# A change to a kernel

A Trainium2 kernel in raw Bass. Each change is traced through the code before it is run; then its result is given, and at the end why.

## The inputs

From the reference program:

~~~python
D_MODEL = 1024
BATCH = 1
SEQ = 1024
DEPTH = 2
HEAD_DIM = 64
N_RET_HEADS = 6
N_GM_HEADS = 4
N_FOX_HEADS = 6
D_RET = N_RET_HEADS * HEAD_DIM
D_GM = N_GM_HEADS * HEAD_DIM
D_FOX = N_FOX_HEADS * HEAD_DIM
D_MIX = D_RET + D_GM + D_FOX
CHUNK = 128
D_FF = 2816
CONV_W = 3
ROPE_BASE = 10000.0
EPS = 1e-6
NEG_INF = -1e30
SPLIT_SIZES = (D_RET, D_RET, D_RET, D_RET, D_GM, D_GM, D_FOX, D_FOX, D_FOX, N_FOX_HEADS)
D_IN = sum(SPLIT_SIZES)
kernel_name = "hybrid_retention_gmlp_fox_block"
_drawn_inputs = setup_inputs
def setup_inputs(seed: int = 0) -> dict:
    key = jax.random.key(seed)
    ks = jax.random.split(key, 20)
    L, D = DEPTH, D_MODEL
    def nrm(k, shape, s):
        return jax.random.normal(k, shape, jnp.float32) * s
    return {
        "x": nrm(ks[0], (BATCH, SEQ, D), 1.0),
        "c": nrm(ks[1], (BATCH, D), 1.0),
        "ada_w": nrm(ks[2], (L, D, 6 * D), 0.5 * D ** -0.5),
        "ada_b": nrm(ks[3], (L, 6 * D), 0.02),
        "norm1_g": 1.0 + nrm(ks[4], (L, D), 0.02),
        "w_in": nrm(ks[5], (L, D, D_IN), D ** -0.5),
        "ret_norm_g": 1.0 + nrm(ks[6], (L, N_RET_HEADS, HEAD_DIM), 0.02),
        "gm_ln_g": 1.0 + nrm(ks[7], (L, D_GM), 0.02),
        "gm_ln_b": nrm(ks[8], (L, D_GM), 0.02),
        "gm_ws": nrm(ks[9], (L, N_GM_HEADS, CHUNK, CHUNK), CHUNK ** -0.5),
        "gm_bs": 1.0 + nrm(ks[10], (L, N_GM_HEADS, CHUNK), 0.02),
        "fox_qn_g": 1.0 + nrm(ks[11], (L, HEAD_DIM), 0.02),
        "fox_kn_g": 1.0 + nrm(ks[12], (L, HEAD_DIM), 0.02),
        "fox_bf": jax.random.uniform(ks[13], (L, N_FOX_HEADS), jnp.float32, 2.0, 6.0),
        "w_o": nrm(ks[14], (L, D_MIX, D), D_MIX ** -0.5),
        "norm2_g": 1.0 + nrm(ks[15], (L, D), 0.02),
        "w_up": nrm(ks[16], (L, D, 2 * D_FF), D ** -0.5),
        "conv_w": nrm(ks[17], (L, CONV_W, 2 * D_FF), CONV_W ** -0.5),
        "conv_b": nrm(ks[18], (L, 2 * D_FF), 0.02),
        "w_down": nrm(ks[19], (L, D_FF, D), D_FF ** -0.5),
    }
def setup_inputs(seed=0):
    import zlib
    import numpy as np
    out = dict(_drawn_inputs(seed))
    spreads = {}
    factors = {'norm1_g': 6.683,
     'ret_norm_g': 8.0,
     'gm_ln_g': 8.0,
     'gm_ln_b': 8.0,
     'gm_bs': 8.0,
     'fox_qn_g': 8.0,
     'fox_kn_g': 8.0,
     'norm2_g': 6.637,
     'conv_b': 7.145}
    for name, (base, spread) in spreads.items():
        noise = np.random.default_rng([zlib.crc32(name.encode()), seed]).standard_normal(out[name].shape)
        drawn = base * np.exp(spread * noise) if base else spread * noise
        out[name] = __import__('jax').numpy.asarray(drawn.astype(out[name].dtype))
    for name, factor in factors.items():
        out[name] = (out[name] * factor).astype(out[name].dtype)
    return out
~~~

## The kernel

This version passes the check below. Parts that the changes do not touch are left out, as marked.

~~~python
from contextlib import ExitStack
import concourse.bass as bass
from concourse import mybir
import numpy as np
F32 = mybir.dt.float32
F32R = mybir.dt.float32r
BF16 = mybir.dt.bfloat16
ALU = mybir.AluOpType
ACT = mybir.ActivationFunctionType
AX = mybir.AxisListType
P = 128
D = 1024
S = 1024
L = 2
KT = D // P
# ... lines 16 to 23 left out
GROUPS = (6, 5)
EPS = 1e-6
MROW, CROW = 96, 64
C3 = 3 * P
CV = DG + 6
MASK = -1e30
MIX_EARLY = (0, 1, 3, 4, 5, 6)
# ... lines 31 to 39 stand in the diff
            self.start[phase] = at
            at += trips * per_trip.get(phase, 0)
        self.head, at = at, 0
        for phase, trips in self.ROUND:
# ... lines 44 to 58 stand in the diff
        if self.n.get(phase, 0):
            v = v + trip * (self.n[phase] * self.unit)
        return v + (base * self.unit + (self.unit == 1))
def units():
    return [(h, g, j, max(0, j - 4 * g) * P) for h in range(2) for g in range(2) for j in range(4 * g + 4)]
def build(nc, t):
    ctx = ExitStack()
    with ctx:
        base = (nc.sbuf_base + 63) // 64 * 64
        top = [base]
        def at(name, shape, dt, offset):
            return nc.alloc_sbuf_tensor_at(name, shape, dt, offset=offset)
        def put(name, shape, dt=F32):
            size = int(np.prod(shape[1:])) * (2 if dt == BF16 else 4)
            o = top[0]
            top[0] = o + (size + 31) // 32 * 32
            return at(name, shape, dt, o)
        hhi = put("hhi", [P, KT, S], F32R)
        hlo_at = top[0]
        hlo = put("hlo", [P, KT, S], F32R)
        mixr = at("mixr", [P, KT, S], F32, hlo_at)
        WCOL = KT * C3
        whi_at, wlo_at = [], []
        whi, wlo, wraw = [], [], []
# ... lines 83 to 104 left out
        qdec = put("qdec", [P, PAIRS, P])
        kdec = put("kdec", [P, PAIRS, 2])
# ... lines 107 to 113 stand in the diff
        rg = put("rg", [P, PAIRS])
        fg = put("fg", [DH, 2])
# ... lines 116 to 120 left out
        fss = put("fss", [P, 32])
# ... lines 122 to 125 left out
        g_at = top[0]
# ... lines 127 to 130 left out
        e_at = top[0]
# ... lines 132 to 159 left out
        rkT = at("rkT", [P, S], F32, e_at + 28672)
        sil = at("sil", [P, S], F32, e_at + 32768)
# ... lines 162 to 183 stand in the diff
            dict(gm=3, pair=22, wo=4, **updn),
            dict(gm=2, pair=11),
# ... lines 186 to 189 left out
        free = [Tally(sem(f"free{b}"), **n) for b, n in enumerate([
            dict(gm=5, pair=10, wo=4, **updn),
            dict(gm=5, pair=9),
            dict(gm=3, pair=22, wo=4, **updn),
            dict(gm=2, pair=11),
            dict(gm=3, pair=21, **dn),
# ... lines 196 to 199 left out
        w_raw = [Tally(sem("w_raw0"), 16, gm=1, pair=1, wo=2, **blocks),
                 Tally(sem("w_raw1"), 16, gm=1, pair=1, wo=1, **blocks)]
        w_hi = [Tally(sem("w_hi0"), gm=4, pair=4, wo=8, **blocks), Tally(sem("w_hi1"), gm=4, pair=4, wo=4, **blocks)]
        w_lo = [Tally(sem("w_lo0"), gm=4, pair=4, wo=8, **blocks), Tally(sem("w_lo1"), gm=4, pair=4, wo=4, **blocks)]
# ... lines 204 to 216 stand in the diff
        fg_scaled = Tally(sem("fg_scaled"), gm=1)
        prep = Tally(sem("prep"), norm1=9)
# ... lines 219 to 242 left out
        r_sq = Tally(sem("r_sq"), pair=1)
        r_rs = Tally(sem("r_rs"), pair=1)
        r_mix = Tally(sem("r_mix"), pair=2)
        st_half = Tally(sem("st_half"), pair=7)
        mix_in = Tally(sem("mix_in"), 16, last=6)
        y_lin = Tally(sem("y_lin"), upA=2, upB=2)
        y_cv = Tally(sem("y_cv"), upA=2, upB=2)
        y_silu = Tally(sem("y_silu"), upA=1, upB=1)
# ... lines 251 to 261 stand in the diff
            for tally in tallies:
                eng.sem_inc(tally.sem, 1)
        def own(eng):
            eng.sem_inc(passed[eng.engine], 1)
        def banks(lead):
# ... lines 267 to 288 stand in the diff
            for k, name in enumerate(("ident", "ones", "bones", "cos", "sin", "decay", "qdec", "kdec", "cdec")):
                dst = dict(ident=ident, ones=ones, bones=bones, cos=cos, sin=sin, decay=decay, qdec=qdec,
                           kdec=kdec, cdec=cdec)[name]
# ... lines 292 to 303 stand in the diff
                own(sp)
                sp.dma_start(chunk(wraw[0], CV, KT), t["w_gv"][l]).then_inc(w_raw[0].sem, 16)
                sp.wait_ge(full[6].sem, full[6].at(n1))
                own(sp)
                sp.dma_start(chunk(wraw[1], DG, KT), t["w_gu"][l]).then_inc(w_raw[1].sem, 16)
# ... lines 309 to 330 left out
                last = (l, "last")
                sp.wait_ge(full[6].sem, full[6].at(last, 1))
                own(sp)
                sp.wait_ge(mix_out.sem, mix_out.at(last))
                own(sp)
                sp.wait_ge(f_out.sem, f_out.at(last))
# ... lines 337 to 348 stand in the diff
                            sp.wait_ge(full[2 * b].sem, full[2 * b].at(pos))
                            own(sp)
                            sp.wait_ge(full[4 + 2 * b].sem, full[4 + 2 * b].at(pos))
                            own(sp)
                            sp.dma_start(chunk(wraw[b], P, KT), t["w_up"][l, f, b]).then_inc(w_raw[b].sem, 16)
                    def down(pos, n, o, following):
                        for b in range(2):
                            sp.wait_ge(full[2 * b].sem, full[2 * b].at(pos))
                            own(sp)
# ... lines 358 to 371 stand in the diff
                               base=0, pattern=[[-1, P]], channel_multiplier=1).then_inc(mask_set, 1)
            pool.affine_select(out=maskT.ap(), in_=maskT.ap(), compare_op=ALU.is_ge, fill=MASK,
                               base=0, pattern=[[1, P]], channel_multiplier=-1).then_inc(mask_set, 1)
            with pool.Fori(0, L) as l:
                n1 = (l, "norm1")
# ... lines 377 to 423 left out
                def pair(pos, p, last):
# ... lines 425 to 441 left out
                    pool.dma_start(mixd[bass.ds(p, 1)].rearrange("a p s -> p (a s)"), ry.ap()).then_inc(mix_out.sem, 16)
                with pool.Fori(0, PAIRS - 1) as p:
# ... lines 444 to 453 stand in the diff
            own(pool)
            pool.dma_start(t["out"], x.ap()).then_inc(out_done, 16)
            pool.wait_ge(out_done, 16)
        @block.tensor
        def _(pe):
# ... lines 459 to 483 left out
            def norm(pos, acc, sq):
                pe.wait_ge(free[6].sem, free[6].at(pos))
                pe.wait_ge(free[7].sem, free[7].at(pos))
                pe.wait_ge(acc_step.sem, acc_step.at(pos))
                for s in range(2):
                    pe.matmul(ps[:, 6 + s, :], ones.ap(), acc[:, s * HALF:(s + 1) * HALF], start=True, stop=False)
                pe.wait_ge(sq_done.sem, sq_done.at(pos))
                for s in range(2):
                    mm = pe.matmul(ps[:, 6 + s, :], ones.ap(), sq[1][:, s * HALF:(s + 1) * HALF], start=False, stop=True)
                mm.then_inc(full[6].sem, 1)
# ... lines 494 to 496 left out
            with pe.Fori(0, L) as l:
# ... lines 498 to 501 left out
                    pe.wait_ge(h_lo.sem, h_lo.at((l, "norm1"), k + 1))
# ... lines 503 to 544 left out
                    pe.wait_ge(prep.sem, prep.at((l, "norm1"), 9))
# ... lines 546 to 652 left out
                for o in range(KT):
                    lead = 2 * (o % 2)
                    b, c, first, cols = ((0, o, 0, C3), (1, o - 3, 0, C3), (0, o - 6, 4, 2 * P))[o // 3]
                    pe.wait_ge(free[lead].sem, free[lead].at(wo, o // 2))
                    if o % 3 == 0:
                        pe.wait_ge(w_lo[b].sem, w_lo[b].at(wo, first + 4))
                    def ready(k):
                        pe.wait_ge(h_lo.sem, h_lo.at(wo, MIX_ORDER.index(k) + 1))
# ... lines 661 to 675 stand in the diff
                                    features(*w[b], part=(k,), done=(k == KT - 1))
                    def down(pos, n, o, following):
                        for b in range(2):
# ... lines 679 to 686 stand in the diff
        @block.scalar
        def _(act):
            def split_hi(b, pos, pieces, size, k=0, raw=0):
                act.wait_ge(w_raw[b].sem, w_raw[b].at(pos, raw + 1))
                n = size // pieces
                for i in range(pieces):
                    act.copy(whi[b][:, i * n:(i + 1) * n], wraw[b][:, i * n:(i + 1) * n]).then_inc(w_hi[b].sem, 1)
            def norm(pos, shift, before_stats):
                before_stats()
                act.wait_ge(full[6].sem, full[6].at(pos, 1))
                act.activation(rstd.ap(), banks(6), ACT.Ln, scale=1.0 / D, bias=epsc.ap()).then_inc(free[6].sem, 1)
                act.wait_ge(free[6].sem, free[6].at(pos, 1))
                act.activation(rstd.ap(), rstd.ap(), ACT.Exp, scale=-0.5).then_inc(rstd_done.sem, 1)
                for k in range(KT):
                    act.wait_ge(h_full.sem, h_full.at(pos, k + 1))
# ... lines 702 to 710 stand in the diff
                if k >= 2:
                    act.wait_ge(acc_step.sem, k + 1)
# ... lines 713 to 719 stand in the diff
                for i in range(TT):
# ... lines 721 to 741 left out
                def pair(pos, following, last):
                    act.wait_ge(wg_raw.sem, wg_raw.at(pos, 1))
                    act.copy(wghi.ap(), wgraw.ap()).then_inc(wg_hi.sem, 1)
                    act.wait_ge(prep.sem, prep.at((l, "norm1"), 9))
# ... lines 746 to 771 left out
                    for u, (h, g, j, t0) in enumerate(units()):
                        b = 2 + u % 4
                        seen[b] += 1
# ... lines 775 to 792 stand in the diff
                    act.activation(rsq.ap(), banks(0), ACT.Square).then_inc(r_sq.sem, 1)
                    act.copy(ry.ap(), banks(0)).then_inc(free[0].sem, 1)
# ... lines 795 to 800 left out
                wo = (l, "wo")
# ... lines 802 to 807 stand in the diff
                        act.wait_ge(acc_step.sem, acc_step.at(wo, o))
# ... lines 809 to 849 stand in the diff
                n = size // pieces
                for i in range(pieces):
                    dve.wait_ge(w_hi[b].sem, w_hi[b].at(pos, k + i + 1))
                    c = slice(i * n, (i + 1) * n)
                    dve.tensor_tensor(wlo[b][:, c], wraw[b][:, c], whi[b][:, c].bitcast(F32), ALU.subtract)\
                        .then_inc(w_lo[b].sem, 1)
# ... lines 856 to 869 left out
            def add_squares(acc, slot, step_pos, k, sq_pos, n):
                dve.wait_ge(sq_done.sem, sq_done.at(sq_pos, n))
                dve.wait_ge(acc_step.sem, acc_step.at(step_pos, k - 1))
# ... lines 873 to 898 stand in the diff
                dve.wait_ge(acc_step.sem, k + 2)
                dve.tensor_tensor(acc1.ap(), acc1.ap(), sq1[k % 2].ap(), ALU.add).then_inc(acc_step.sem, 1)
            with dve.Fori(0, L) as l:
# ... lines 902 to 909 stand in the diff
                for i in range(TT):
# ... lines 911 to 948 left out
                def pair(pos, p, following, last):
                    dve.wait_ge(wg_hi.sem, wg_hi.at(pos, 1))
                    dve.tensor_tensor(wglo.ap(), wgraw.ap(), wghi[:, :].bitcast(F32), ALU.subtract).then_inc(wg_lo.sem, 1)
                    dve.wait_ge(prep.sem, prep.at((l, "norm1"), 9))
# ... lines 953 to 998 left out
                    for h in range(2):
                        dve.tensor_scalar(kd[:, :, h * DH:(h + 1) * DH], rot[:, :, 2 + h, :],
# ... lines 1001 to 1006 stand in the diff
                        dve.wait_ge(pv_done.sem, pv_done.at(pos, done))
                        bank = 6 + g if h == 0 else g
                        if n:
                            before = (free[6].sem, free[6].at(pos, 2)), (free[7].sem, free[7].at(pos, 1)), \
                                (free[0].sem, free[0].at(pos, 9))
                            dve.wait_ge(*before[n - 1])
                        dve.reciprocal(rden.ap(), ps[DH:P, bank, :]).then_inc(den_inv.sem, 1)
# ... lines 1014 to 1022 stand in the diff
                    for n in range(TT):
                        dve.wait_ge(y_done.sem, y_done.at(pos, max(0, n - 1)))
                        dve.tensor_tensor(qd[n % 2].ap(), rqT[:, n * P:(n + 1) * P], qp, ALU.mult).then_inc(qd_done.sem, 1)
# ... lines 1026 to 1071 left out
                for o in range(KT):
                    lead = 2 * (o % 2)
                    dve.wait_ge(full[lead].sem, full[lead].at(wo, o // 2 + 1))
                    dve.scalar_tensor_tensor(x[:, o, :], banks(lead), mcol[:, 16 + o:17 + o], x[:, o, :], ALU.mult, ALU.add)\
                        .then_inc(free[lead].sem, 1)
                    if o == 4:
# ... lines 1078 to 1108 stand in the diff
                            xo = x[:, bass.ds(2 * o + b, 1), :].rearrange("p a s -> p (a s)")
                            dve.wait_ge(free[4 + 2 * b].sem, free[4 + 2 * b].at(pos))
# ... lines 1111 to 1124 stand in the diff
    inv = f(10000.0) ** (-np.arange(half, dtype=f) / f(half))
    ang = np.arange(S, dtype=f)[:, None] * inv[None, :]
# ... lines 1127 to 1142 left out
def layout(v):
    c = np.ascontiguousarray
    cols = lambda a: c(a.reshape(L, -1, P).transpose(2, 0, 1))
# ... lines 1146 to 1154 left out
    wo = v["w_o"]
# ... lines 1156 to 1159 left out
        mix.append(parts(np.concatenate([qr[:, :, s], kr[:, :, s], vr[:, :, s]], axis=2)))
    mix += [parts(wo[:, :, 0:C3]), parts(wo[:, :, C3:2 * C3])]
# ... lines 1162 to 1171 stand in the diff
        w_gate=c(np.stack([parts(gr[:, :, p * P:(p + 1) * P]) for p in range(PAIRS)], axis=1)),
        w_o2=parts(wo[:, :, 2 * C3:]),
# ... lines 1174 to 1195 left out
~~~

## The check

Each version is built for the chip and then run in the instruction-level simulator with its race detector on. The run must end, and the outputs must be finite and agree with the reference within bounds. A version can fail by a data race, a semaphore race, a deadlock, NaN or inf, wrong values, a read of memory that it has not written, or a refusal by the build. The simulator fills memory that was never written with NaN and refuses most reads of bytes that still belong to an earlier tile.

## Change 1, to the kernel above

~~~diff
--- before.py
+++ after.py
@@ -31,9 +31,11 @@
 MIX_ORDER = (*MIX_EARLY, 7, 2)
 class Tally:
     ORDER = (("norm1", 1), ("gm", 1), ("pair", PAIRS - 1), ("last", 1), ("wo", 1), ("norm2", 1))
-    ROUND = (("upA", GROUPS[0]), ("dnA", KT // 2), ("upB", GROUPS[1]), ("dnB", KT // 2))
-    def __init__(self, sem, unit=1, before=0, **per_trip):
+    ROUND = (("upF", 1), ("upA", GROUPS[0] - 1), ("dnA", KT // 2), ("upB", GROUPS[1]), ("dnB", KT // 2))
+    def __init__(self, sem, unit=1, before=0, rounds=2, **per_trip):
         per_trip.setdefault("last", per_trip.get("pair", 0))
+        per_trip.setdefault("upF", per_trip.get("upA", 0))
+        self.rounds = rounds
         self.sem, self.n, self.unit, self.before = sem, per_trip, unit, before
         self.start, at = {}, 0
         for phase, trips in self.ORDER:
@@ -44,15 +46,15 @@
             self.start[phase] = at
             at += trips * per_trip.get(phase, 0)
         self.round = at
-        self.layer = self.head + 2 * self.round
+        self.layer = self.head + rounds * self.round
     def at(self, pos, k=0):
         l, phase = pos[0], pos[1]
         base = self.start[phase] + k + self.before
         v = l * (self.layer * self.unit)
-        if phase in ("upA", "dnA", "upB", "dnB"):
+        if phase in ("upF", "upA", "dnA", "upB", "dnB"):
             base += self.head
-            if self.round:
-                v = v + pos[2] * (self.round * self.unit)
+            if self.rounds == 2:
+                base += pos[2] * self.round
             trip = pos[3]
         else:
             trip = pos[2] if len(pos) > 2 else 0
@@ -107,7 +109,11 @@
         cdec = put("cdec", [P, PAIRS])
         maskb = put("maskb", [P, S], BF16)
         maskT = put("maskT", [P, P])
-        mod = put("mod", [P, L, 48])
+        dots = put("dots", [P, 48])
+        dot = put("dot", [P, 2])
+        adab = put("adab", [P, L, 48])
+        n1g = put("n1g", [P, L, KT])
+        n2g = put("n2g", [P, L, KT])
         mcol = put("mcol", [P, 48])
         cw = put("cw", [P, FT, 2, 3])
         cb = put("cb", [P, FT, 2])
@@ -162,22 +168,23 @@
         qd = [at(f"qd{i}", [P, P], F32, e_at + 18432 + 512 * i) for i in range(2)]
         end = e_at + 36864
         fmix = at("fmix", [P, S], F32, end)
-        sc = [at(f"sc{i}", [P, 2 * P], F32, end + 4096 + 1024 * i) for i in range(2)]
+        sc = [at(f"sc{i}", [P, 2 * P], F32, o) for i, o in enumerate((e_at + 19456, end + 4096))]
         mrow = at("mrow", [16, P], F32, end + 4096)
-        assert end + 6144 <= nc.sbuf_usable_end, (end + 6144, nc.sbuf_usable_end)
+        assert end + 5120 <= nc.sbuf_usable_end, (end + 5120, nc.sbuf_usable_end)
         condb = at("condb", [P, D], F32, e_at)
-        adat = [at(f"adat{i}", [P, D], F32, e_at + 4096 * (i + 1)) for i in range(8)]
-        adab = at("adab", [P, L, 48], F32, wlo_at[0])
-        n1g = at("n1g", [P, L, KT], F32, wlo_at[0] + 512)
-        n2g = at("n2g", [P, L, KT], F32, wlo_at[0] + 1024)
+        adat = [at(f"adat{i}", [P, D], F32, e_at + 4096 * (i + 1)) for i in range(4)]
+        condo = at("condo", [P, D], F32, g_at)
+        adao = [at(f"adao{i}", [P, D], F32, o) for i, o in enumerate((g_at + 4096, *(e_at + 24576 + 4096 * i for i in range(3))))]
+        condm = at("condm", [P, D], F32, whi_at[0] + 8192)
+        adam = [at(f"adam{i}", [P, D], F32, wlo_at[i] + 4096) for i in range(2)]
         ps = ctx.enter_context(nc.psum_tensor("ps", [P, 8, HALF], F32))
         xs = nc.dram_tensor("xs", [KT, P, S], F32, kind="Internal").ap()
         mixd = nc.dram_tensor("mixd", [KT, P, S], F32, kind="Internal").ap()
         cumd = nc.dram_tensor("cumd", [6, S], F32, kind="Internal").ap()
         def sem(name):
             return ctx.enter_context(nc.semaphore(name))
-        updn = dict(upA=1, upB=1)
-        dn = dict(dnA=1, dnB=1)
+        updn = dict(upF=0, upA=1, upB=1)
+        dn = dict(upF=1, dnA=1, dnB=1)
         full = [Tally(sem(f"full{b}"), **n) for b, n in enumerate([
             dict(gm=5, pair=8, wo=4, **updn),
             dict(gm=5, pair=8),
@@ -204,13 +211,18 @@
         wg_raw = Tally(sem("wg_raw"), 16, pair=1)
         wg_hi = Tally(sem("wg_hi"), pair=1)
         wg_lo = Tally(sem("wg_lo"), pair=1)
-        sq_done = Tally(sem("sq_done"), before=8, wo=8, dnB=2)
-        acc_step = Tally(sem("acc_step"), before=8, wo=8, dnB=2)
+        sq_done = Tally(sem("sq_done"), before=8, rounds=1, wo=8, dnB=2)
+        acc_step = Tally(sem("acc_step"), before=8, rounds=1, wo=8, dnB=2)
         rstd_done = Tally(sem("rstd_done"), norm1=1, norm2=1)
         h_full = Tally(sem("h_full"), norm1=8, norm2=8)
         h_hi = Tally(sem("h_hi"), norm1=8, norm2=8, wo=8)
         h_lo = Tally(sem("h_lo"), norm1=8, norm2=8, wo=8)
-        mod_ready = Tally(sem("mod_ready"), norm1=1)
+        c_in = Tally(sem("c_in"), 16, before=1, wo=1, norm2=1)
+        cond_done = Tally(sem("cond_done"), before=1, wo=1, norm2=1)
+        ada_in = [Tally(sem(f"ada_in{i}"), 16, before=6, wo=6, dnA=int(i < 2), dnB=int(i == 1)) for i in range(4)]
+        ada_dot = Tally(sem("ada_dot"), before=24, wo=24, dnA=2, dnB=1)
+        dot_kept = Tally(sem("dot_kept"), dnA=2, dnB=1)
+        mod_ready = Tally(sem("mod_ready"), norm1=2, wo=2)
         x_saved = Tally(sem("x_saved"), 16, norm1=8)
         x_back = Tally(sem("x_back"), 16, wo=8)
         par_in = Tally(sem("par_in"), 16, norm1=9)
@@ -251,11 +263,9 @@
         g_full = Tally(sem("g_full"), upA=1, upB=1)
         g_hi = Tally(sem("g_hi"), upA=1, upB=1)
         g_lo = Tally(sem("g_lo"), upA=1, upB=1)
-        const_in, x_in, c_in, cond_done = sem("const_in"), sem("x_in"), sem("c_in"), sem("cond_done")
-        ada_in = [sem(f"ada_in{i}") for i in range(4)]
-        ada_dot, mod_fix, once, mask_zero, mask_set, out_done = (
-            sem(n) for n in ("ada_dot", "mod_fix", "once", "mask_zero", "mask_set", "out_done"))
-        NCONST = 11
+        const_in, x_in, once, mask_zero, mask_set, out_done = (
+            sem(n) for n in ("const_in", "x_in", "once", "mask_zero", "mask_set", "out_done"))
+        NCONST = 12
         passed = {e: sem(f"passed_{e.name}") for e in (mybir.EngineType.Pool, mybir.EngineType.SP, mybir.EngineType.PE,
                                                        mybir.EngineType.DVE)}
         def start_at_one(eng, *tallies):
@@ -267,22 +277,22 @@
             return ps[:, lead:lead + 2, :].rearrange("p b c -> p (b c)")
         def chunk(buf, cols, k):
             return buf[:, 0:k * cols].rearrange("p (k c) -> p k c", k=k)
-        def mlp_phases(eng, l, j, up, down, first=None, between=None):
-            if first is not None:
-                first(l, j)
+        def mlp_phases(eng, l, j, up, down, between=None):
             for n, (phase_up, phase_dn) in enumerate((("upA", "dnA"), ("upB", "dnB"))):
                 g = GROUPS[n]
                 if n == 0:
-                    up((l, phase_up, j, 0), n, 0, (l, phase_up, j, 1))
+                    up((l, "upF", j, 0), n, 0, (l, "upA", j, 0))
                 with eng.Fori(1 - n, g - 1) as i:
-                    up((l, phase_up, j, i), n, i, (l, phase_up, j, i + 1))
-                up((l, phase_up, j, g - 1), n, g - 1, (l, phase_dn, j, 0))
-                if between is not None and n == 1:
-                    between(l, j)
+                    up((l, phase_up, j, i + (n - 1)), n, i, (l, phase_up, j, i + n))
+                up((l, phase_up, j, g - 2 + n), n, g - 1, (l, phase_dn, j, 0))
+                if between is not None and n == 1 and j == 1:
+                    between(l)
                 with eng.Fori(0, KT // 2 - 1) as o:
                     down((l, phase_dn, j, o), n, o, (l, phase_dn, j, o + 1))
                 o = KT // 2 - 1
-                down((l, phase_dn, j, o), n, o, (l, "upB", j, 0) if n == 0 else None)
+                down((l, phase_dn, j, o), n, o, (l, "upB", j, 0) if n == 0 else (l, "upF", 1, 0) if j == 0 else None)
+        def ada_tile_of(j, n, o, i):
+            return 12 * j + (2 * o + i if n == 0 else 8 + o)
         block = ctx.enter_context(nc.Block())
         @block.sync
         def _(sp):
@@ -292,12 +302,11 @@
                 sp.dma_start(dst.ap(), t[name]).then_inc(const_in, 16)
             sp.dma_start(n1g.ap(), t["norm1_g"]).then_inc(const_in, 16)
             sp.dma_start(n2g.ap(), t["norm2_g"]).then_inc(const_in, 16)
-            for n in range(48 * L):
+            sp.dma_start(adab.ap(), t["ada_b"]).then_inc(const_in, 16)
+            for n in range(24):
                 if n >= 4:
-                    sp.wait_ge(ada_dot, n - 3)
-                sp.dma_start(adat[n % 4].ap(), t["ada_w"][n // 48, (n % 48) * P:(n % 48 + 1) * P, :])\
-                    .then_inc(ada_in[n % 4], 16)
-            sp.wait_ge(mod_fix, 4)
+                    sp.wait_ge(ada_dot.sem, n - 2)
+                sp.dma_start(adat[n % 4].ap(), t["ada_next"][L - 1, n]).then_inc(ada_in[n % 4].sem, 16)
             with sp.Fori(0, L) as l:
                 n1 = (l, "norm1")
                 sp.wait_ge(full[4].sem, full[4].at(n1))
@@ -337,12 +346,20 @@
                 own(sp)
                 for k in MIX_EARLY:
                     sp.dma_start(mixr[:, k, :], mixd[k]).then_inc(mix_in.sem, 16)
-                sp.wait_ge(full[0].sem, full[0].at(pos, 2))
+                sp.wait_ge(r_mix.sem, r_mix.at(pos))
                 own(sp)
-                sp.dma_start(chunk(wraw[0], 2 * P, KT), t["w_o2"][l]).then_inc(w_raw[0].sem, 16)
+                for n in range(24):
+                    if n >= 4:
+                        sp.wait_ge(ada_dot.sem, ada_dot.at(pos, n - 3))
+                        own(sp)
+                    sp.dma_start(adao[n % 4].ap(), t["ada_rest"][l, n]).then_inc(ada_in[n % 4].sem, 16)
+                    if n == 9:
+                        sp.wait_ge(full[0].sem, full[0].at(pos, 2))
+                        own(sp)
+                        sp.dma_start(chunk(wraw[0], 2 * P, KT), t["w_o2"][l]).then_inc(w_raw[0].sem, 16)
                 sp.wait_ge(full[2].sem, full[2].at((l, "norm2")))
                 own(sp)
-                with sp.Fori(0, 2) as j:
+                for j in range(2):
                     def up(pos, n, i, following):
                         f = j * sum(GROUPS) + n * GROUPS[0] + i
                         for b in range(2):
@@ -358,14 +375,17 @@
                             sp.wait_ge(full[4 + 2 * b].sem, full[4 + 2 * b].at(pos))
                             own(sp)
                             sp.dma_start(chunk(wraw[b], P, GROUPS[n]), t[("w_dnA", "w_dnB")[n]][l, j, 2 * o + b]).then_inc(w_raw[b].sem, 16)
+                        sp.wait_ge(ada_dot.sem, ada_dot.at(pos))
+                        own(sp)
+                        for i in range(n, 2):
+                            sp.dma_start(adam[i].ap(), t["ada_next"][l, ada_tile_of(j, n, o, i)]).then_inc(ada_in[i].sem, 16)
                     mlp_phases(sp, l, j, up, down)
         @block.gpsimd
         def _(pool):
             start_at_one(pool, prep, ws_mask)
             pool.memset(maskb.ap(), 0.0).then_inc(mask_zero, 1)
             pool.memset(maskT.ap(), 0.0).then_inc(mask_zero, 1)
-            pool.dma_start(condb.ap(), t["c"].partition_broadcast(P)).then_inc(c_in, 16)
-            pool.dma_start(adab.ap(), t["ada_b"]).then_inc(c_in, 16)
+            pool.dma_start(condb.ap(), t["c"].partition_broadcast(P)).then_inc(c_in.sem, 16)
             pool.dma_start(x.ap(), t["x"]).then_inc(x_in, 16)
             pool.wait_ge(mask_zero, 2)
             pool.affine_select(out=maskb[:, S - P:S], in_=maskb[:, S - P:S], compare_op=ALU.is_ge, fill=MASK,
@@ -444,10 +464,16 @@
                     pair((l, "pair", p), p, False)
                 pair((l, "last"), PAIRS - 1, True)
                 wo = (l, "wo")
+                pool.wait_ge(full[6].sem, full[6].at(wo))
+                own(pool)
+                pool.dma_start(condo.ap(), t["c"].partition_broadcast(P)).then_inc(c_in.sem, 16)
                 pool.wait_ge(pv_done.sem, pv_done.at(wo))
                 own(pool)
                 for k in range(KT):
                     pool.dma_start(x[:, k, :], xs[k]).then_inc(x_back.sem, 16)
+                pool.wait_ge(full[0].sem, full[0].at(wo, 2))
+                own(pool)
+                pool.dma_start(condm.ap(), t["c"].partition_broadcast(P)).then_inc(c_in.sem, 16)
             end = (L, "norm1")
             pool.wait_ge(free[4].sem, free[4].at(end))
             pool.wait_ge(free[6].sem, free[6].at(end))
@@ -661,15 +687,16 @@
                     features(lead, chunk(whi[b], cols, KT)[:, :, c * P:(c + 1) * P],
                              chunk(wlo[b], cols, KT)[:, :, c * P:(c + 1) * P], hhi, hlo, MIX_ORDER, ready if o == 0 else None)
                 norm((l, "norm2"), acc2, sq2)
-                with pe.Fori(0, 2) as j:
+                for j in range(2):
                     def up(pos, n, i, following):
-                        w = [(2 * b, chunk(whi[b], P, KT), chunk(wlo[b], P, KT), hhi, hlo, range(KT)) for b in range(2)]
+                        lead = 4 if pos[1] == "upF" else 0
+                        w = [(lead + 2 * b, chunk(whi[b], P, KT), chunk(wlo[b], P, KT), hhi, hlo, range(KT)) for b in range(2)]
                         for b in range(2):
                             pe.wait_ge(w_lo[b].sem, w_lo[b].at(pos, 1))
-                            pe.wait_ge(free[2 * b].sem, free[2 * b].at(pos))
-                            if not (n == 0 and isinstance(i, int) and i == 0):
+                            pe.wait_ge(free[lead + 2 * b].sem, free[lead + 2 * b].at(pos))
+                            if lead == 0:
                                 features(*w[b])
-                        if n == 0 and isinstance(i, int) and i == 0:
+                        if lead:
                             for k in range(KT):
                                 pe.wait_ge(h_lo.sem, h_lo.at((l, "norm2"), k + 1))
                                 for b in range(2):
@@ -679,8 +706,7 @@
                             pe.wait_ge(w_lo[b].sem, w_lo[b].at(pos, 1))
                             pe.wait_ge(free[4 + 2 * b].sem, free[4 + 2 * b].at(pos))
                             def ready(k):
-                                g_pos = (pos[0], ("upA", "upB")[n], pos[2], k)
-                                pe.wait_ge(g_lo.sem, g_lo.at(g_pos, 1))
+                                pe.wait_ge(g_lo.sem, g_lo.at((l, ("upF", "upB")[n], j, 0), k + 1))
                             features(4 + 2 * b, chunk(whi[b], P, GROUPS[n]), chunk(wlo[b], P, GROUPS[n]), ghi, glo,
                                      range(GROUPS[n]), ready if b == 0 else None)
                     mlp_phases(pe, l, j, up, down)
@@ -702,9 +728,9 @@
                     act.activation(hhi[:, k, :], hf[k % 2].ap(), ACT.Identity, bias=mcol[:, shift + k:shift + k + 1])\
                         .then_inc(h_hi.sem, 1)
             start_at_one(act, *w_hi, wg_hi, sq_done, rstd_done, h_hi, v_gelu, ln_rs, gate_s, fq_in, rq_in, f_sq, f_rs,
-                         r_sq, r_rs, y_lin, y_silu, g_hi)
-            act.wait_ge(c_in, 32)
-            act.activation(condb.ap(), condb.ap(), ACT.Silu).then_inc(cond_done, 1)
+                         r_sq, r_rs, y_lin, y_silu, g_hi, cond_done)
+            act.wait_ge(c_in.sem, 16)
+            act.activation(condb.ap(), condb.ap(), ACT.Silu).then_inc(cond_done.sem, 1)
             act.wait_ge(x_in, 16)
             act.wait_ge(once, 3)
             for k in range(KT):
@@ -713,7 +739,6 @@
                 act.activation(sq1[k % 2].ap(), x[:, k, :], ACT.Square).then_inc(sq_done.sem, 1)
             with act.Fori(0, L) as l:
                 n1 = (l, "norm1")
-                act.wait_ge(mod_fix, 4)
                 norm(n1, 0, lambda: split_hi(0, (l, "gm"), 4, KT * CV))
                 gm = (l, "gm")
                 split_hi(1, gm, 4, KT * DG)
@@ -775,18 +800,20 @@
                         act.wait_ge(full[b].sem, full[b].at(pos, seen[b]))
                         act.wait_ge(pv_done.sem, pv_done.at(pos, max(0, u - 3)))
                         act.activation(prob[:, u % 4, t0:HALF], ps[:, b, t0:HALF], ACT.Exp).then_inc(free[b].sem, 1)
-                        if u == 11:
-                            for b in range(2):
-                                split_hi(b, following, 4, KT * C3)
-                    if last:
-                        act.wait_ge(mix_in.sem, mix_in.at(pos, 6))
-                        for k in MIX_EARLY:
-                            act.copy(hhi[:, k, :], mixr[:, k, :]).then_inc(h_hi.sem, 1)
+                        if 4 <= u < 12:
+                            b, i = divmod(u - 4, 4)
+                            if i == 0:
+                                act.wait_ge(w_raw[b].sem, w_raw[b].at(following, 1))
+                            c = slice(i * KT * C3 // 4, (i + 1) * KT * C3 // 4)
+                            act.copy(whi[b][:, c], wraw[b][:, c]).then_inc(w_hi[b].sem, 1)
                     act.wait_ge(full[2].sem, full[2].at(pos, 17))
                     act.copy(rqT.ap(), banks(2)).then_inc(free[2].sem, 1)
                     act.wait_ge(full[4].sem, full[4].at(pos, 17))
                     act.mul(rkT.ap(), banks(4), DH ** -0.5).then_inc(free[4].sem, 1)
                     if last:
+                        act.wait_ge(mix_in.sem, mix_in.at(pos, 6))
+                        for k in MIX_EARLY:
+                            act.copy(hhi[:, k, :], mixr[:, k, :]).then_inc(h_hi.sem, 1)
                         act.wait_ge(free[1].sem, free[1].at(pos, 9))
                         act.copy(hhi[:, MIX_ORDER[6], :], fmix.ap()).then_inc(h_hi.sem, 1)
                     act.wait_ge(y_done.sem, y_done.at(pos, 8))
@@ -802,6 +829,8 @@
                 pair((l, "last"), wo, True)
                 act.wait_ge(r_mix.sem, r_mix.at(wo))
                 act.copy(hhi[:, MIX_ORDER[7], :], ry.ap()).then_inc(h_hi.sem, 1)
+                act.wait_ge(c_in.sem, c_in.at(wo, 1))
+                act.activation(condo.ap(), condo.ap(), ACT.Silu).then_inc(cond_done.sem, 1)
                 for o in range(KT):
                     act.wait_ge(free[2 * (o % 2)].sem, free[2 * (o % 2)].at(wo, o // 2 + 1))
                     if o >= 2:
@@ -809,41 +838,43 @@
                     act.activation(sq2[o % 2].ap(), x[:, o, :], ACT.Square).then_inc(sq_done.sem, 1)
                     if o == 3:
                         split_hi(0, wo, 4, KT * 2 * P, raw=1)
-                norm((l, "norm2"), 24, lambda: None)
+                norm((l, "norm2"), 24, lambda: [split_hi(b, (l, "upF", 0, 0), 1, KT * P) for b in range(2)])
+                act.wait_ge(c_in.sem, c_in.at((l, "norm2"), 1))
+                act.activation(condm.ap(), condm.ap(), ACT.Silu).then_inc(cond_done.sem, 1)
                 act.wait_ge(par_in.sem, par_in.at(n1, 9))
-                with act.Fori(0, 2) as j:
+                for j in range(2):
                     def split_block(b, pos):
                         if pos is not None:
-                            g = {"upA": KT, "upB": KT, "dnA": GROUPS[0], "dnB": GROUPS[1]}[pos[1]]
+                            g = {"upF": KT, "upA": KT, "upB": KT, "dnA": GROUPS[0], "dnB": GROUPS[1]}[pos[1]]
                             split_hi(b, pos, 1, g * P)
-                    def first(l, j):
-                        for b in range(2):
-                            split_block(b, (l, "upA", j, 0))
                     def up(pos, n, i, following):
                         f = j * sum(GROUPS) + n * GROUPS[0] + i
+                        lead = 4 if pos[1] == "upF" else 0
                         for b, y in enumerate((ya, yb)):
-                            act.wait_ge(full[2 * b].sem, full[2 * b].at(pos, 1))
+                            act.wait_ge(full[lead + 2 * b].sem, full[lead + 2 * b].at(pos, 1))
                             if b == 0:
                                 act.wait_ge(g_lo.sem, g_lo.at(pos))
-                            act.activation(y.ap(), banks(2 * b), ACT.Identity, scale=cw[:, bass.ds(f, 1), b, 2:3].rearrange("p a b -> p (a b)"),
-                                           bias=cb[:, bass.ds(f, 1), b]).then_inc(y_lin.sem, 1)
-                            split_block(b, following)
+                            act.activation(y.ap(), banks(lead + 2 * b), ACT.Identity, bias=cb[:, bass.ds(f, 1), b],
+                                           scale=cw[:, bass.ds(f, 1), b, 2:3].rearrange("p a b -> p (a b)"))\
+                                .then_inc(y_lin.sem, 1)
                             if b == 0:
-                                act.wait_ge(free[0].sem, free[0].at(pos, 1))
+                                split_block(b, following)
+                                act.wait_ge(free[lead].sem, free[lead].at(pos, 1))
                                 act.activation(ya.ap(), ya.ap(), ACT.Silu).then_inc(y_silu.sem, 1)
                         act.wait_ge(g_full.sem, g_full.at(pos, 1))
                         act.copy(ghi[:, bass.ds(i, 1), :].rearrange("p a s -> p (a s)"), ya.ap()).then_inc(g_hi.sem, 1)
+                        split_block(1, following)
                     def down(pos, n, o, following):
                         for b in range(2):
                             if following is not None:
                                 act.wait_ge(full[4 + 2 * b].sem, full[4 + 2 * b].at(pos, 1))
                                 split_block(b, following)
-                        for b in range(2 * n):
+                        for b in range(2 * n * j):
                             act.wait_ge(free[4 + 2 * b].sem, free[4 + 2 * b].at(pos, 1))
                             act.wait_ge(acc_step.sem, acc_step.at(pos, b))
                             act.activation(sq1[b].ap(), x[:, bass.ds(2 * o + b, 1), :].rearrange("p a s -> p (a s)"),
                                            ACT.Square).then_inc(sq_done.sem, 1)
-                    mlp_phases(act, l, j, up, down, first)
+                    mlp_phases(act, l, j, up, down)
         @block.vector
         def _(dve):
             def split_lo(b, pos, pieces, size, k=0):
@@ -873,26 +904,19 @@
                 dve.tensor_tensor(acc.ap(), acc.ap(), slot.ap(), ALU.add).then_inc(acc_step.sem, 1)
             start_at_one(dve, *free, *w_lo, wg_lo, acc_step, h_full, h_lo, mod_ready, fg_scaled, ln_step, gate_v, f_ss, f_norm,
                          neg_max, den_inv, rot_step, qd_done, r_mix, st_half, y_cv, g_full, g_lo)
+            start_at_one(dve, ada_dot, dot_kept)
             dve.memset(epsc.ap(), EPS).then_inc(once, 1)
             dve.memset(state[0].ap(), 0.0).then_inc(once, 1)
             dve.memset(state[1].ap(), 0.0).then_inc(once, 1)
-            dve.wait_ge(cond_done, 1)
-            for n in range(48 * L):
-                dve.wait_ge(ada_in[n % 4], 16 * (n // 4 + 1))
+            dve.memset(fss.ap(), 0.0).then_inc(once, 1)
+            dve.wait_ge(cond_done.sem, 2)
+            for n in range(24):
+                dve.wait_ge(ada_in[n % 4].sem, 16 * (n // 4 + 1))
                 dve.tensor_tensor_reduce(adat[n % 4].ap(), adat[n % 4].ap(), condb.ap(), 1.0, 0.0, ALU.mult, ALU.add,
-                                         mod[:, n // 48, n % 48:n % 48 + 1]).then_inc(ada_dot, 1)
-            dve.wait_ge(ada_dot, 48 * L)
-            dve.wait_ge(c_in, 32)
+                                         dots[:, n:n + 1]).then_inc(ada_dot.sem, 1)
             dve.wait_ge(const_in, 16 * NCONST)
-            dve.tensor_tensor(mod.ap(), mod.ap(), adab.ap(), ALU.add).then_inc(mod_fix, 1)
-            dve.wait_ge(mod_fix, 1)
-            for n, g in ((0, n1g), (1, n2g)):
-                c = slice(24 * n + 8, 24 * n + 16)
-                dve.scalar_tensor_tensor(mod[:, :, c], mod[:, :, c], 1.0, g.ap(), ALU.add, ALU.mult).then_inc(mod_fix, 1)
-            dve.wait_ge(mod_fix, 3)
-            dve.memset(fss.ap(), 0.0).then_inc(mod_fix, 1)
-            dve.wait_ge(mod_fix, 4)
-            dve.wait_ge(mask_set, 1)
+            dve.wait_ge(ada_dot.sem, 25)
+            dve.wait_ge(mask_set, 2)
             dve.memset(acc1.ap(), 0.0).then_inc(acc_step.sem, 1)
             for k in range(KT - 1):
                 dve.wait_ge(sq_done.sem, k + 2)
@@ -902,8 +926,14 @@
                 n1 = (l, "norm1")
                 dve.wait_ge(free[4].sem, free[4].at(n1))
                 dve.wait_ge(free[6].sem, free[6].at(n1))
-                dve.tensor_copy(mcol.ap(), mod[:, bass.ds(l, 1), :].rearrange("p a c -> p (a c)")).then_inc(mod_ready.sem, 1)
+                dve.wait_ge(dot_kept.sem, dot_kept.at(n1))
+                dve.tensor_tensor(mcol[:, 0:24], dots[:, 0:24], adab[:, bass.ds(l, 1), 0:24].rearrange("p a c -> p (a c)"),
+                                  ALU.add).then_inc(mod_ready.sem, 1)
                 dve.wait_ge(mod_ready.sem, mod_ready.at(n1, 1))
+                dve.scalar_tensor_tensor(mcol[:, 8:16], mcol[:, 8:16], 1.0,
+                                         n1g[:, bass.ds(l, 1), :].rearrange("p a c -> p (a c)"), ALU.add, ALU.mult)\
+                    .then_inc(mod_ready.sem, 1)
+                dve.wait_ge(mod_ready.sem, mod_ready.at(n1, 2))
                 norm(n1, 0, 8, lambda: split_lo(0, (l, "gm"), 4, KT * CV))
                 gm = (l, "gm")
                 split_lo(1, gm, 4, KT * DG)
@@ -1001,6 +1031,8 @@
                                           kdec[:, bass.ds(p, 1), h:h + 1].rearrange("p a b -> p (a b)"), DH ** -0.5,
                                           ALU.mult, ALU.mult).then_inc(rot_step.sem, 1)
                     dve.wait_ge(rot_step.sem, rot_step.at(pos, 8))
+                    for b in range(2):
+                        split_lo(b, following, 4, KT * C3)
                     done = 0
                     for n, (h, g) in enumerate(((0, 0), (0, 1), (1, 0), (1, 1))):
                         done += 4 * g + 4
@@ -1014,9 +1046,6 @@
                         dve.wait_ge(den_inv.sem, den_inv.at(pos, n + 1))
                         dve.tensor_tensor(fmix[h * DH:(h + 1) * DH, g * HALF:(g + 1) * HALF], ps[0:DH, bank, :], rden.ap(),
                                           ALU.mult).then_inc(free[bank].sem, 1)
-                        if n == 1:
-                            for b in range(2):
-                                split_lo(b, following, 4, KT * C3)
                     dp = decay[:, bass.ds(p, 1), :].rearrange("p a c -> p (a c)")
                     qp = qdec[:, bass.ds(p, 1), :].rearrange("p a c -> p (a c)")
                     dve.wait_ge(free[2].sem, free[2].at(pos, 17))
@@ -1078,31 +1107,48 @@
                         split_lo(0, wo, 4, KT * 2 * P, k=4)
                     if o > 0:
                         add_squares(acc2, sq2[(o - 1) % 2], wo, o + 1, wo, o)
-                norm((l, "norm2"), 24, 32, lambda: None)
-                with dve.Fori(0, 2) as j:
+                    if o == 0:
+                        dve.wait_ge(cond_done.sem, cond_done.at(wo, 1))
+                    for n in range(4 * o, min(4 * o + 4, 24)):
+                        dve.wait_ge(ada_in[n % 4].sem, ada_in[n % 4].at(wo, n // 4 + 1))
+                        dve.tensor_tensor_reduce(adao[n % 4].ap(), adao[n % 4].ap(), condo.ap(), 1.0, 0.0, ALU.mult, ALU.add,
+                                                 dots[:, 24 + n:25 + n]).then_inc(ada_dot.sem, 1)
+                    if o == 6:
+                        dve.wait_ge(ada_dot.sem, ada_dot.at(wo, 24))
+                        dve.tensor_tensor(mcol[:, 24:48], dots[:, 24:48],
+                                          adab[:, bass.ds(l, 1), 24:48].rearrange("p a c -> p (a c)"), ALU.add)\
+                            .then_inc(mod_ready.sem, 1)
+                        dve.wait_ge(mod_ready.sem, mod_ready.at(wo, 1))
+                        dve.scalar_tensor_tensor(mcol[:, 32:40], mcol[:, 32:40], 1.0,
+                                                 n2g[:, bass.ds(l, 1), :].rearrange("p a c -> p (a c)"), ALU.add, ALU.mult)\
+                            .then_inc(mod_ready.sem, 1)
+                dve.wait_ge(mod_ready.sem, mod_ready.at(wo, 2))
+                norm((l, "norm2"), 24, 32, lambda: [split_lo(b, (l, "upF", 0, 0), 1, KT * P) for b in range(2)])
+                for j in range(2):
                     def split_block(b, pos):
                         if pos is not None:
-                            g = {"upA": KT, "upB": KT, "dnA": GROUPS[0], "dnB": GROUPS[1]}[pos[1]]
+                            g = {"upF": KT, "upA": KT, "upB": KT, "dnA": GROUPS[0], "dnB": GROUPS[1]}[pos[1]]
                             split_lo(b, pos, 1, g * P)
-                    def first(l, j):
-                        for b in range(2):
-                            split_block(b, (l, "upA", j, 0))
                     def up(pos, n, i, following):
                         f = j * sum(GROUPS) + n * GROUPS[0] + i
+                        lead = 4 if pos[1] == "upF" else 0
                         for b, y in enumerate((ya, yb)):
                             dve.wait_ge(y_lin.sem, y_lin.at(pos, b + 1))
-                            dve.scalar_tensor_tensor(y[:, 1:S], banks(2 * b)[:, 0:S - 1], cw[:, bass.ds(f, 1), b, 1:2].rearrange("p a b -> p (a b)"),
-                                                     y[:, 1:S], ALU.mult, ALU.add).then_inc(y_cv.sem, 1)
-                            dve.wait_ge(y_cv.sem, y_cv.at(pos, b + 1))
-                            dve.scalar_tensor_tensor(y[:, 2:S], banks(2 * b)[:, 0:S - 2], cw[:, bass.ds(f, 1), b, 0:1].rearrange("p a b -> p (a b)"),
-                                                     y[:, 2:S], ALU.mult, ALU.add).then_inc(free[2 * b].sem, 1)
-                            split_block(b, following)
+                            for tap in (1, 2):
+                                w = cw[:, bass.ds(f, 1), b, 2 - tap:3 - tap].rearrange("p a b -> p (a b)")
+                                dve.scalar_tensor_tensor(y[:, tap:S], banks(lead + 2 * b)[:, 0:S - tap], w, y[:, tap:S],
+                                                         ALU.mult, ALU.add).then_inc((y_cv, free[lead + 2 * b])[tap - 1].sem, 1)
+                                if tap == 1:
+                                    dve.wait_ge(y_cv.sem, y_cv.at(pos, b + 1))
+                            if b == 0:
+                                split_block(b, following)
                         dve.wait_ge(y_silu.sem, y_silu.at(pos, 1))
-                        dve.wait_ge(free[2].sem, free[2].at(pos, 1))
+                        dve.wait_ge(free[lead + 2].sem, free[lead + 2].at(pos, 1))
                         dve.tensor_tensor(ya.ap(), ya.ap(), yb.ap(), ALU.mult).then_inc(g_full.sem, 1)
                         dve.wait_ge(g_hi.sem, g_hi.at(pos, 1))
                         dve.tensor_tensor(glo[:, bass.ds(i, 1), :].rearrange("p a s -> p (a s)"), ya.ap(),
                                           ghi[:, bass.ds(i, 1), :].rearrange("p a s -> p (a s)").bitcast(F32), ALU.subtract).then_inc(g_lo.sem, 1)
+                        split_block(1, following)
                     def down(pos, n, o, following):
                         for b in range(2):
                             dve.wait_ge(full[4 + 2 * b].sem, full[4 + 2 * b].at(pos, 1))
@@ -1111,14 +1157,24 @@
                             dve.scalar_tensor_tensor(xo, banks(4 + 2 * b), mcol[:, bass.ds(2 * o + (40 + b), 1)], xo,
                                                      ALU.mult, ALU.add).then_inc(free[4 + 2 * b].sem, 1)
                             split_block(b, following)
-                        if n == 1:
+                        if j == 0 and n == 0 and isinstance(o, int) is False:
+                            dve.wait_ge(cond_done.sem, cond_done.at((l, "norm2"), 1))
+                        for i in range(n, 2):
+                            dve.wait_ge(ada_in[i].sem, ada_in[i].at(pos, 1))
+                            dve.wait_ge(dot_kept.sem, dot_kept.at(pos, i - n))
+                            dve.tensor_tensor_reduce(adam[i].ap(), adam[i].ap(), condm.ap(), 1.0, 0.0, ALU.mult, ALU.add,
+                                                     dot[:, i:i + 1]).then_inc(ada_dot.sem, 1)
+                            dve.wait_ge(ada_dot.sem, ada_dot.at(pos, i - n + 1))
+                            dve.tensor_copy(dots[:, bass.ds(ada_tile_of(j, n, o, i), 1)], dot[:, i:i + 1])\
+                                .then_inc(dot_kept.sem, 1)
+                        if n * j == 1:
                             add_squares(acc1, sq1[0], pos, 2, pos, 1)
                             if following is not None:
                                 add_squares(acc1, sq1[1], pos, 3, pos, 2)
-                    def between(l, j):
+                    def between(l):
                         dve.wait_ge(g_lo.sem, g_lo.at((l, "upB", j, GROUPS[1] - 1), 1))
                         dve.memset(acc1.ap(), 0.0).then_inc(acc_step.sem, 1)
-                    mlp_phases(dve, l, j, up, down, first, between)
+                    mlp_phases(dve, l, j, up, down, between)
 def tables():
     f = np.float32
     half = DH // 2
@@ -1162,10 +1218,11 @@
     up = v["w_up"].reshape(L, KT, P, 2, FT, P).transpose(0, 4, 3, 2, 1, 5)
     down = v["w_down"].reshape(L, 2, sum(GROUPS), P, KT, P)
     down = down.transpose(0, 1, 4, 3, 2, 5)
+    ada = v["ada_w"].transpose(0, 2, 1).reshape(L, 48, P, D)
     return dict(
         x=c(v["x"][0].T.reshape(KT, P, S).transpose(1, 0, 2)),
         c=c(v["c"][0]),
-        ada_w=c(v["ada_w"].transpose(0, 2, 1)), ada_b=cols(v["ada_b"]),
+        ada_next=c(np.roll(ada[:, :24], -1, axis=0)), ada_rest=c(ada[:, 24:]), ada_b=cols(v["ada_b"]),
         norm1_g=cols(v["norm1_g"]), norm2_g=cols(v["norm2_g"]),
         w_gv=parts(np.concatenate([vg, ff], axis=2)), w_gu=parts(ug),
         w_mix=c(np.stack(mix, axis=1)),
~~~

### Trace

1. The diff in order.
- `Tally`: adds phase `upF` and `rounds`; `at` uses a static `pos[2]`.
- SBUF: `mod` is replaced by `dots`, `dot`, `adab`, `n1g`, `n2g`. `sc[0]` and `sc[1]` move. New aliases are `condo`/`adao` (at `g_at` and `e_at+24576`), `condm` (`whi_at[0]+8192`) and `adam` (`wlo_at[i]+4096`).
- Tallies: `updn`/`dn` get `upF`. `sq_done`/`acc_step` get `rounds=1`. `c_in`, `cond_done`, `ada_in`, `ada_dot`, `dot_kept` and `mod_ready` become or change tallies.
- `mlp_phases`: `upF` peeled, j unrolled, `following` crosses j.
- SP: 24 initial tiles, 24 in wo, and 1 or 2 per down trip.
- Pool: loads `condo` and `condm`.
- PE: `upF` uses banks 4 to 7, and `ready` counts from `upF`.
- ACT: splits move, and silu of `condo` and `condm` is added.
- DVE: dots in the prologue, in wo and in down; `mcol` is built in halves; splits move.
- Host: `ada_next`, `ada_rest`.

2. Initial ada counts. `start_at_one(dve, ada_dot, dot_kept)` gives `ada_dot`=1. SP at n=4 waits for 2 (tile 0 done), and at n=23 for 21 (tiles 0 to 19). Both match the slot n%4. DVE waits `cond_done.sem, 2`: one from the start, one from the silu. `ada_dot` 25 means all 24. These close.

3. Tile indices. `ada_tile_of` at n=0 gives 12j + 0..7, and at n=1 gives 12j + 8..11, which is 24 tiles over j=0,1. `np.roll(..., -1)` makes `ada_next[L-1]` layer 0 and `ada_next[0]` layer 1. Correct.

4. `ada_in` values. `ada_in[0]` per layer: 6 + 2*4 = 14. `ada_in[1]`: 6 + 2*8 = 22. In down, n=0 issues i=0 and 1, and n=1 issues only i=1, matching `dnA=int(i < 2), dnB=int(i == 1)`. For `ada_dot`, a layer is 24 + 2*(8+4) = 48, and `dot_kept` is 24. Consistent with the loops.

5. `upF` indices. For n=0, i runs 1 to 4 with pos `i + (n - 1)` = 0 to 3, then `g - 2 + n` = 4: five upA trips after upF. For n=1, i is 0 to 3, then 4. `g_lo.at((l,"upF",j,0), k+1)` is continuous into upA. Banks 4 and 6 count `upF=1` in `dn`, and banks 0 and 2 count `upF=0`. Agrees.

6. `acc_step` in dnB, j=1: one memset, two adds in each of o=0,1,2, one at o=3, giving 8 = 4*2. Before trip 3 the value is the memset plus six adds, exactly `acc_step.at(pos, 1)`. So the ACT wait `acc_step.at(pos, b)` at b=1 is already met when trip 3 starts. This matters below.

7. `dot` column reuse. The reduce waits `dot_kept.at(pos, i - n)`, and the copy waits `ada_dot.at(pos, i - n + 1)`; both close the same-engine hazards the DRAIN does not cover. `cond_done` for `condm` is awaited in the first dynamic trip of dnA, j=0. Covered.

8. `condm`'s first write. Pool waits `full[0].at(wo, 2)`, so o=0 and o=2 are done. MATMULs complete in program order, by the Trainium skill's TensorE page, so the C3 block in `whi[0]` is finished. The wo third block is KT*2*128*4 = 8192 bytes, ending just where `condm` starts. MLP blocks take at most 4096 bytes. No overlap inside the layer.

9. `condm`'s last read against the next layer. Question: who next writes `whi_at[0]+8192` onward? ACT in layer 1 does `norm(n1, 0, lambda: split_hi(0, (l, "gm"), 4, KT * CV))`. CV is `DG + 6`. `w_gv` joins `vg` and the six `ff` columns; with D_GM = 256, CV = 262. KT*CV = 2096 elements, 8384 bytes. Its fourth piece covers elements 1572 to 2095, bytes 6288 to 8383. Bytes 8192 to 8383 belong to `condm`.

10. Ordering of that write after the last reduce. The final down trip (l=0, j=1, n=1, o=3) on DVE runs: residual add b=0, residual add b=1 (raises `free[6]`), wait `ada_in[1]`, `tensor_tensor_reduce(adam[1], adam[1], condm, ...)` (raises `ada_dot`), copy (raises `dot_kept`), add_squares.
- ACT in that trip waits `free[4].at(pos,1)`, `free[6].at(pos,1)` and `acc_step` as in step 6. All can be met before the reduce reads `condm`, so ACT squares and goes on.
- ACT's next wait is `w_raw[0].at(gm, 1)`. SP raises it after `full[4].at(n1)`, a PE count. PE's last down trip needs `w_lo`, `free[4]` and `g_lo` from earlier DVE work only.
- SP's `ada_dot.at(pos)` in the last trip covers trip 2's reduce, not trip 3's.
- `dot_kept.at(n1)` is awaited by DVE alone. ACT in `norm` calls `before_stats()` before any wait on `full[6]` or `h_full`.

No chain runs from the last reduce to ACT's fourth copy. The read of `condm[:, 0:48]` and the write of `whi[0]` are unordered. The old ACT wait on `mod_fix` is gone, and it concerned only the prologue.

11. Could time hide it? The reduce waits for a DMA from DRAM issued in that same trip, while ACT waits for another DMA; either may come first. A detector that follows semaphore edges sees none.

12. `adam` at the same boundary: `wlo_at[i]+4096` is next written by DVE's own `split_lo`, after the DVE wait on `ada_dot`. Safe.

13. `mcol`: columns 24 to 47 are rewritten at wo o=6 after `ada_dot.at(wo, 24)`, and ACT reads them after `h_full`. `adao[1..3]` cover e_at+24576 to +36864, over `rkT` and `sil`, and SP waits `r_mix`. `sc[0]` at e_at+19456 begins where `qd[1]` ends. What lies at `g_at` during wo is in omitted lines.

14. Weighing: counts, indices and host layout hold. The one unclosed pair is the last read of `condm` against ACT's gm split of layer 1, overlapping by 192 bytes because CV is 262, not 256. Values may even be right in simulated time, yet the accesses have no ordering, so the forecast is a data race at the layer boundary.

Verdict before the run: it fails with a data race (chance of passing: 12 in 100).

### Result

The version failed with a data race.

~~~text
RaceCondition: Single-core race (core 0)
WRITE(wraw1_57) without proper synchronization with prior op WRITE(adam1_154) that updates ada_in1 to 448, but this WRITE only waited on ada_in1 >= 432. Both are SDMA packets (numbered per (queue, engine) ring, over the whole run, in the order their producers registered them): prior is packets on HWDGE queue of SP (qSPDynamicHW) engines 0,1,2,3,4,5,6,7,8,9,10,11,12,13,14,15 (#179 on engine 0); current is packets on HWDGE queue of SP (qSPDynamicHW) engines 0,1,2,3,4,5,6,7,8,9,10,11,12,13,14,15 (#181 on engine 0): same ring (engine 0), but no packet from #179 up to (not including) #181 carries D [cut]
Prior Instruction I-1292 :  SP DMACopy out=[dt.float32@adam1_154_set:[[1024, 128], [1, 1024]], R64[SP_bcreg0_lo:SP_bcreg0_hi]] in=[dt.float32@in_ada_next_set:R[SP_tmp_572][[1024, 128], [1, 1024]], R64[SP_bcreg0_lo:SP_bcreg0_hi]] queue=qSPDynamicHW mode=Copy oob_is_err=True cce_op=AluOpType.bypass single_packet=False ant_dge_precooked=True  update:S[ada_in1]+=16
Current Instruction I-240 :  SP DMACopy out=[dt.float32@wraw1_57_set:[[3072, 128], [1, 2048]], R64[SP_bcreg0_lo:SP_bcreg0_hi]] in=[dt.float32@in_w_gu_set:R[SP_tmp_238][[2048, 128], [1, 2048]], R64[SP_bcreg0_lo:SP_bcreg0_hi]] queue=qSPDynamicHW mode=Copy oob_is_err=True cce_op=AluOpType.bypass single_packet=False ant_dge_precooked=True  update:S[w_raw1]+=16
~~~

## Trying a fix

The printed part of the message (cut after `carries D`) names two SP writes: `adam[1]`, raising `ada_in1` to 448, and the next layer's `w_gu` load into `wraw[1]`, ordered only behind 432. Layer 0 ends at 16*(6+22) = 448; 432 is down trip 2, through `ada_dot.at(pos)`. Nothing makes SP wait for trip 3's tile or its reduce. Likely `wraw[1]` starts at `wlo_at[1]`: 8192 bytes of `w_gu` then cover `adam[1]` at +4096. Placing `adam` there and adding the down loads set it off; step 12 considered only `split_lo`. SP must wait for `ada_dot.at(n1)`. Before `w_gv`, that wait also orders ACT's first split, through `w_raw[0]`, after the last `condm` read, closing the separate pair of steps 9 and 10.

~~~diff
--- before.py
+++ after.py
@@ -311,4 +311,6 @@
                 n1 = (l, "norm1")
                 sp.wait_ge(full[4].sem, full[4].at(n1))
+                own(sp)
+                sp.wait_ge(ada_dot.sem, ada_dot.at(n1))
                 own(sp)
                 sp.dma_start(chunk(wraw[0], CV, KT), t["w_gv"][l]).then_inc(w_raw[0].sem, 16)
~~~

`ada_dot.at(n1)` is 25 in layer 0, reached in the prologue, and 73 in layer 1, reached only by the last reduce, which itself waited for 448 on `ada_in1`. Both gm loads and ACT's split then follow that reduce. It needs no later SP work, so no deadlock is expected. No buffer or count changes. The remaining risk is a hidden fault in layer 1 or in the left-out users of the aliased regions; a pass is more likely than not. Chance of passing: 80 in 100.

The patched version passed the check.

The pass confirms that waiting for the last reduce closes the reported pair. That `wraw[1]` starts at `wlo_at[1]` was a guess at left-out lines; the one wait shows no separate proof for `condm`. The patched version, not run on a chip, cures the fault. It gives up overlap of the `w_gv` load with that reduce; waits before `w_gu` and before ACT's split would keep it. "No buffer or count changes" is false: `own(sp)` raises `passed` once more per layer.

## Why change 1 failed

The rule that decides is on the DMA page of the Trainium skill: the same queue does not order two DMAs; the completion semaphore does. Before the change the ada loads ended in the prologue and SP waited `mod_fix`, so this load met no ada buffer. A chip can be harmed: tile and weights may mix, or the in-place reduce may overwrite weights.

The trace in hindsight. The forecast was right, but by another pair than the one reported. Step 10 decided it: SP's last `ada_dot.at(pos)` "covers trip 2's reduce, not trip 3's", and nothing later closes that. It followed this to `condm` against ACT's copy into `whi[0]`; those 192 bytes (8192 to 8383) recount correctly.

Step 12 is false: "is next written by DVE's own `split_lo`, after the DVE wait on `ada_dot`. Safe." The next writer is SP's `w_gu` DMA, which waited on no later `ada_dot`. The step rested on a left-out allocation. Step 14's "The one unclosed pair" is false for the same reason.

The patched version does not have the `condm` race: ACT waits `w_raw[0]`, whose DMA is now issued after `ada_dot.at(n1)`. Its pass also speaks against a fault at `g_at`, which step 13 left open.

To carry over. When scratch tiles are placed in the unused tail of weight buffers inside a loop, check the loop's back edge: the next iteration's first write that overlaps a scratch tile, be it a load or an engine's copy, must be ordered after the last trip's scratch DMA and its reader, and a write through any alias of those bytes counts.
